# A change to a kernel

A Trainium2 kernel in raw Bass. Each change is traced through the code before it is run; then its result is given, and at the end why.

## The inputs

From the reference program:

~~~python
D_MODEL = 1024
BATCH = 1
SEQ = 512
DEPTH = 2
N_EVEN = (DEPTH + 1) // 2
N_ODD = DEPTH // 2
GLA_HEADS = 4
GLA_DK = 64
GLA_DV = 128
GLA_GATE_RANK = 16
GLA_GATE_TAU = 16.0
GLA_CHUNK = 64
DSA_HEADS = 4
DSA_HEAD_DIM = 128
IDX_HEADS = 8
IDX_DIM = 64
DSA_TOPK = 256
POOL_WINDOWS = (2, 4, 8, 16)
POOL_GROUPS = 4
POOL_CH = 128
SB_HEADS = 4
SB_HEAD_DIM = 128
BLOCK_Q = 128
ROPE_THETA = 10000.0
NORM_EPS = 1e-6
D_FF = ((8 * D_MODEL + 3 * 256 - 1) // (3 * 256)) * 256
AB_SPLITS = (GLA_HEADS * GLA_DK, GLA_HEADS * GLA_DK, GLA_HEADS * GLA_DV, GLA_GATE_RANK,
             GLA_HEADS * GLA_DV,
             DSA_HEADS * DSA_HEAD_DIM, DSA_HEADS * DSA_HEAD_DIM, DSA_HEADS * DSA_HEAD_DIM,
             IDX_HEADS * IDX_DIM, IDX_DIM, IDX_HEADS)
AB_IN = sum(AB_SPLITS)
D_MIX_AB = GLA_HEADS * GLA_DV + DSA_HEADS * DSA_HEAD_DIM
CD_SPLITS = (POOL_GROUPS * POOL_CH, SB_HEADS * SB_HEAD_DIM, SB_HEADS * SB_HEAD_DIM,
             SB_HEADS * SB_HEAD_DIM)
def setup_inputs(seed=0):
    out = dict(first_inputs(seed))
    for name, value in second_inputs(seed + 1).items():
        if name != "x":
            out[name + "_2"] = value
    return out
def setup_inputs(seed=0):
    import zlib
    import numpy as np
    out = dict(_drawn_inputs(seed))
    spreads = {}
    factors = {'gla_gate_b': 8.0,
     'gla_out_norm': 2.89,
     'dsa_q_norm': 8.0,
     'dsa_k_norm': 8.0,
     'sb_q_norm': 6.277,
     'sb_k_norm': 6.545,
     'diff_lambda_2': 6.458,
     'diff_subln_w_2': 7.854,
     'norm2_w_2': 3.494,
     'final_norm_w_2': 2.838}
    for name, (base, spread) in spreads.items():
        noise = np.random.default_rng([zlib.crc32(name.encode()), seed]).standard_normal(out[name].shape)
        drawn = base * np.exp(spread * noise) if base else spread * noise
        out[name] = __import__('jax').numpy.asarray(drawn.astype(out[name].dtype))
    for name, factor in factors.items():
        out[name] = (out[name] * factor).astype(out[name].dtype)
    return out
~~~

## The kernel

This version passes the check below. Parts that the changes do not touch are left out, as marked.

~~~python
import numpy as np
from contextlib import ExitStack
import concourse.bass as bass
from concourse import mybir
F32 = mybir.dt.float32
F32R = mybir.dt.float32r
I32 = mybir.dt.int32
ALU = mybir.AluOpType
ACT = mybir.ActivationFunctionType
AX = mybir.AxisListType.X
P = 128
D = 1024
KC = D // P
S = 512
NT = S // P
META = 16
SM = S + META
UNIT = 1024
RING = 4
DEPTH = 2
D_FF = 2816
FF = D_FF // P
# ... lines 23 to 30 left out
RH, RDV = 4, 256
FH, FHD = 8, 64
# ... lines 33 to 36 left out
NEG = -1.0e30
# ... lines 38 to 54 left out
ADA_UNITS = 4
ADA_FIRST = 2 * D // S
ADA_REST = 6
ADA_LATE = FF // 2 - 1
ADA_LAST = DEPTH * 6 * D // S - ADA_FIRST - ADA_REST - ADA_LATE
# ... lines 60 to 66 left out
REL_ENDS = REL_FIRST + (NT - 1) * IH // 2
LATE_TILES = [*(("qk", t) for t in (0, 4, 1, 5, 2, 6, 3, 7)), *(("gr", t) for t in range(4))]
# ... lines 69 to 79 stand in the diff
MIX_EARLY = 5
SQK_TILES = (0, 4, 1, 5, 2, 6, 3, 7)
# ... lines 82 to 87 left out
def build(nc, A, plan):
    ctx = ExitStack()
    with ctx:
        def sb(name, shape, dt=F32):
            return ctx.enter_context(nc.sbuf_tensor(name, shape, dt))
        sems = {}
        def sem(name):
            if name not in sems:
                sems[name] = ctx.enter_context(nc.semaphore(name))
            return sems[name]
# ... lines 98 to 101 left out
        full = [sem(f"full{b}") for b in range(8)]
        drained = [sem(f"drained{b}") for b in range(8)]
# ... lines 104 to 113 left out
        mod = sb("mod", [P, 2 * 48])
        coef = sb("coef", [P, KC])
        ones = sb("ones", [P, P])
        small_at = nc.sbuf_base
        small = sb("small", [P, 64])
# ... lines 119 to 121 left out
        cond = sb("cond", [P, KC])
# ... lines 123 to 126 left out
        ps = ctx.enter_context(nc.psum_tensor("ps", [P, 8, S], F32))
        late_w = [sq, rs]
# ... lines 129 to 149 left out
        TEMP, BIAS = (5, 7), (4, 7)
        NORMS = {st: n for n, st in enumerate(("n0", "f0", "n1", "f1", "n2", "f2", "nf"))}
        def C(name):
            return consts[:, _C[name][0]:_C[name][1]]
        def V(name, i=0, n=1):
            a = _V[name][0] + i
            return vecs[:, a:a + n]
# ... lines 157 to 175 left out
        G, _ = area(at0, ("gb", 2, S), ("gL", 2, S), ("eb", 2, S), ("QD", 2, S), ("KD", 2, S),
                    ("st", 2, NCH, P), ("ada_acc", S), ("ada_w", 2, S))
        T, _ = area(at0, ("P", 2, S), ("PT", 2, S))
# ... lines 179 to 188 left out
        GLOW = slice(SMALL_AT, SMALL_AT + GRANK)
        SMALL = slice(SMALL_AT, SMALL_AT + GRANK + IH)
        over_eb = G["eb"].rearrange("p a b -> p (a b)")
        kd_tm = over_eb.rearrange("p (a b) -> p a b", b=2 * P)
        QD, KD = G["QD"], G["KD"]
        SCORE = G["st"].rearrange("p a b c -> p (a b c)").rearrange("p (a b) -> p a b", b=S)
# ... lines 195 to 200 stand in the diff
            return L0["tabs"][:, TABLES[name], :]
        def mixed(k):
# ... lines 203 to 242 left out
        uses = {}
# ... lines 244 to 247 left out
        def ready(eng, name, i=None):
            b, k = uses[name]
            if name in by_unit:
                read, n, step = by_unit[name]
                eng.wait_ge(read, n if i is None else i * step + n)
            else:
                eng.wait_ge(full[b], full_count[name])
            return b
        def was_drained(eng, name, i=None):
            b, k = uses[name]
            eng.wait_ge(drained[b], k + 1 if i is None else i + (k + 1))
# ... lines 259 to 264 left out
        nuse = [0] * 8
        nfull = [0] * 8
        @block.tensor
        def _(pe):
            def claim(b, name, unit_ends=False):
                if nuse[b]:
                    pe.wait_ge(drained[b], nuse[b])
                uses[name] = (b, nuse[b])
                nuse[b] += 1
                if not unit_ends:
                    nfull[b] += 1
                    full_count[name] = nfull[b]
# ... lines 277 to 309 left out
                pe.wait_ge(sem("x_summed"), (KC - 1) * (NORMS[st] + 1))
                pe.matmul(ps[:, 6, :], ones[:, :], tail_sum, start=True, stop=False)
                pe.wait_ge(sem("x_squared"), KC * (NORMS[st] + 1))
                pe.matmul(ps[:, 6, :], ones[:, :], sq[:, 1, :], start=False, stop=True).then_inc(full[6], 1)
            def raw_tile(st, n, b, s, raw, shifted):
                if shifted:
                    bank = BIAS[n // 2]
# ... lines 317 to 319 left out
                        pe.wait_ge(sem("x_summed"), (KC - 1) * (NORMS[st] + 1))
                        pe.wait_ge(sem("shift_split"), shift_uses[st])
                    for k in range(KC):
                        for w in (uppers, lowers):
                            pe.matmul(ps[:, bank, 2 * (n % 2):2 * (n % 2) + 2], w[:, s, k * P:(k + 1) * P], shift_halves[:, k, :],
                                      start=k == 0 and w is uppers, stop=k == KC - 1 and w is lowers,
                                      skip_group_check=True)
# ... lines 327 to 373 left out
            def sb_after(hd, tiles, b):
# ... lines 375 to 377 left out
                for j in tiles:
                    w = S - j * P
                    mm = pe.matmul(ps[:, b, at:at + w], C("after"), L1["nl"][:, j, 0:w], start=True, stop=True,
                                   skip_group_check=True)
# ... lines 382 to 437 left out
            def tm_group(name, off, meta=None, first=4, between=None):
                for j in range(4):
# ... lines 440 to 442 left out
                    for kk in range(2):
# ... lines 444 to 457 left out
                        if meta is not None and k:
                            if k == 1:
                                claim(meta, (name, "m"), True)
                            for kc in (0, 1) if k == 1 else (k,):
                                half = slice(kc % 2 * S, (kc % 2 + 1) * S)
# ... lines 463 to 470 left out
            def column_sum(name, b, src, sem_in, count, n=S):
                claim(b, name)
                pe.wait_ge(sem_in, count)
                pe.matmul(ps[:, b, 0:n], ones[:, :], src, start=True, stop=True).then_inc(full[b], 1)
# ... lines 475 to 485 left out
            def bank_loop(n_iter, banks, names, per_result=1):
                base = {}
                for n, (b, name) in enumerate(zip(banks, names)):
                    uses[name] = (b, nuse[b])
                    u = loop["base"] + (n + 1) * per_result - 1
                    by_unit[name] = (emptied[u % RING], u // RING + 1, loop["step"])
                    base[b] = nuse[b]
                    nuse[b] += n_iter
# ... lines 494 to 508 stand in the diff
            for j in range(ADA_UNITS):
                for g in range(ADA_FIRST):
                    stream("ada_first", g * ADA_UNITS + j, 1)
                pe.wait_ge(sem(f"first_rows_filled{j}"), 32)
                for k in range(2 * j, 2 * j + 2):
                    for g in range(2):
                        mm = pe.matmul(ps[0:1, 4 + g, :], cond[:, k:k + 1], first_w[j * ADA_FIRST + 2 + g][:, k % 2, :],
                                       start=k == 0, stop=k == KC - 1)
                        if k == KC - 1:
                            mm.then_inc(full[4 + g], 1)
                if j == ADA_UNITS - 2:
                    claim(6, ("n0", "ss"))
                    pe.wait_ge(sem("x_summed"), KC - 1)
                    pe.matmul(ps[:, 6, :], ones[:, :], tail_sum, start=True, stop=True).then_inc(full[6], 1)
            claim(7, "ada_first")
            for g in range(2):
                pe.wait_ge(sem("first_made"), g + 1)
                for c in range(NT):
                    at = g * NT + c
                    pe.matmul(ps[:, 7, at:at + 1], first_acc[g][:, c * P:(c + 1) * P], ones[:, 0:1],
                              start=True, stop=True, skip_group_check=True)
            for g in range(2):
                was_drained(pe, ("ada_row", g))
                for c in range(NT):
                    at = (2 + g) * NT + c
# ... lines 534 to 545 stand in the diff
                take = bank_loop(FF // 2, range(4), [(st, "up", q) for q in range(4)])
                for q in range(4):
# ... lines 548 to 556 stand in the diff
                        s = slot(i, q)
                        for k in range(KC):
                            if q == 0:
# ... lines 560 to 568 stand in the diff
                    for k in range(KC):
                        mm = pe.matmul(ps[:, 6, 0:META], ones[:, :], sq[:, 0, k * META:(k + 1) * META],
                                       start=k == 0, stop=k == KC - 1)
                    mm.then_inc(full[6], 1)
                stream(f"w2_{layer}", 0, KC * FFU)
                slot = ring_loop(2, 4 * FFU)
                last_tile[st] = loop["base"] + (KC - 1) * FFU
                hidden = {FF - 2: (drained[1], nuse[1]), FF - 1: (drained[3], nuse[3])}
# ... lines 577 to 587 left out
                            mm.then_inc(emptied[s], 1)
                    mm.then_inc(emptied[s], 1)
# ... lines 590 to 599 stand in the diff
                            down_tile(i, q)
            def first_mix_out():
# ... lines 602 to 639 left out
            def first_pair():
                late = 3
                rows = slice(0, SMALL.stop)
# ... lines 643 to 666 left out
            def idx_swap(t):
                claim(7, ("qk_swap", t))
                pe.wait_ge(sem("idx_copied"), TURN_ORDER.index(t) + 1)
                pe.matmul(ps[:, 7, :], C("swap64"), L0["idx"][:, t - 8, :], start=True, stop=True).then_inc(full[7], 1)
            def gate_in():
# ... lines 672 to 674 left out
                for p in range(2):
                    claim((4, 7)[p], ("gz", p))
                    pe.matmul(ps[:, (4, 7)[p], :], gate_up[GLOW, p * P:(p + 1) * P], glow[GLOW, :],
                              start=True, stop=True).then_inc(full[(4, 7)[p]], 1)
                claim(6, "iw")
                for i in range(1, NT):
# ... lines 681 to 686 stand in the diff
                r = (hd % 2) * IDIM
                claim(b, ("rel", n))
                if n == 0:
                    was_drained(pe, ("qk_swap", 11))
                pe.matmul(ps[:, b, 0:(i + 1) * P], L0["idx"][r:r + IDIM, hd // 2, i * P:(i + 1) * P],
                          L0["idx"][r:r + IDIM, 4, 0:(i + 1) * P], start=True, stop=True).then_inc(full[b], 1)
            def idx_double():
# ... lines 694 to 697 left out
                for part, b in enumerate((0, 7)):
                    pe.matmul(ps[:, b, :], doubles[:, part * P:(part + 1) * P], L0["idx"][0:IDIM, 4, :],
                              start=True, stop=True).then_inc(full[b], 1)
# ... lines 701 to 703 left out
            idx_swap(9)
            fm_tile(("qk", 11), next_bank(), x_halves, halfway=lambda: idx_swap(10))
# ... lines 706 to 713 stand in the diff
            stream("ab", 1, 4)
            for v in range(4):
# ... lines 716 to 721 left out
            def state_transposes(p):
# ... lines 723 to 726 left out
                mm.then_inc(full[p], 1)
            def states(p):
                was_drained(pe, ("gv", NT - 1))
                was_drained(pe, ("kdT", p))
                for n in range(NCH - 1):
# ... lines 732 to 741 left out
                    if n >= NCH - 3:
                        mm.then_inc(full[5 + n % 2], 1)
            def gla_scores(head):
# ... lines 745 to 750 left out
                mm.then_inc(full[5], 1)
            def gla_outputs(head):
# ... lines 753 to 764 left out
                mm.then_inc(full[6], 1)
            def dsa_scores(n):
# ... lines 767 to 769 left out
                pe.matmul(ps[:, 0, 0:(i + 1) * P], L0["qk"][:, hd, i * P:(i + 1) * P],
                          L0["qk"][:, 4 + hd, 0:(i + 1) * P], start=True, stop=True).then_inc(full[0], 1)
            def dsa_transposes(n):
# ... lines 773 to 777 left out
                mm.then_inc(full[4], 1)
            def dsa_outputs(n):
# ... lines 780 to 785 left out
                mm.then_inc(full[4], 1)
            def qk_swap(x):
# ... lines 788 to 790 left out
                pe.matmul(ps[:, 7, :], C("swap128"), L0["qk"][:, t, :], start=True, stop=True).then_inc(full[7], 1)
            def late_part(h):
# ... lines 793 to 804 left out
                if h in ATT_AT:
                    gla_scores(ATT_AT.index(h))
# ... lines 807 to 810 left out
                if h % 2 and 0 <= h // 2 - 1 < len(QK_TILES):
                    x = h // 2 - 1
# ... lines 813 to 820 stand in the diff
                fm_tile((name, t), 2 + s % 2, x_halves, halfway=lambda: late_part(2 * s + 1))
            first_mix_out()
# ... lines 823 to 855 left out
            def ret_scores(n):
# ... lines 857 to 860 left out
                pe.matmul(ps[0:kp, n % 2, 0:S - q0], RET["rk"][:, hd, k0:k0 + kp], RET["rq"][:, hd, q0:S],
                          start=True, stop=True).then_inc(full[n % 2], 1)
            def ret_var(hd):
# ... lines 864 to 867 left out
                mm.then_inc(full[7], 1)
# ... lines 869 to 921 left out
            def diff_scores(n):
# ... lines 923 to 927 left out
                def rows(m):
# ... lines 929 to 966 left out
            def conv_piece(t, what):
                name, half = what
# ... lines 969 to 1066 left out
        def _(act):
            chain = [0]
            def link(ins):
                chain[0] += 1
                ins.then_inc(sem("act_chain"), 1)
                act.wait_ge(sem("act_chain"), chain[0])
            def f(out, in_, func, **kw):
                return act.activation(out, in_, func, **kw)
            def drain(ins, b):
                return ins.then_inc(drained[b], 1)
            def drain_link(ins, name):
                drain(ins, uses[name][0])
                was_drained(act, name)
# ... lines 1080 to 1098 left out
                    act.wait_ge(sem("x_summed"), (KC - 1) * n + k - 1)
                f(sq[:, k % 2, :], xres[:, k, :], ACT.Square).then_inc(sem("x_squared"), 1)
            def scale(st, k, weight):
# ... lines 1102 to 1106 left out
                f(ps[:, TEMP[k % 2], :], xres[:, k, :], ACT.Copy, scale=weight[:, k:k + 1]).then_inc(sem("x_scaled"), 1)
# ... lines 1108 to 1112 left out
            def late_load(unit, m):
                act.dma_start(late_w[m][:, :, :], A["ada_late"][unit, :, :, :]).then_inc(sem(f"late_filled{m}"), 16)
            def ffn(st):
                if st == "f0":
# ... lines 1117 to 1123 left out
                    for m in range(2):
                        act.wait_ge(sem(f"late_read{m}"), 2 * ADA_LATE)
# ... lines 1126 to 1129 left out
            def ffn_pass(st, i, late=0):
                for p in range(2):
# ... lines 1132 to 1136 left out
                    else:
                        b = ready(act, g, i)
                        act.wait_ge(drained[uses[u][0]], i + uses[u][1])
                        drain(f(gate[:, p, :], ps[:, b, :], ACT.Silu), b)
                    if p < late:
                        for m in range(2):
                            act.wait_ge(sem(f"late_read{m}"), i * 2 + (p + 1))
                            late_load(i * 4 + (2 * p + m + 2), m)
            def last_load(unit):
                act.dma_start(last_w[unit % 2], A["ada_late"][ADA_LATE * ADA_UNITS + unit, :, :, :])\
                    .then_inc(sem(f"last_filled{unit % 2}"), 16)
            def rest_load(n):
                if n >= ADA_REST * ADA_UNITS:
                    return
# ... lines 1151 to 1160 stand in the diff
            for k in range(KC):
                square("n0", None, k)
# ... lines 1163 to 1166 left out
            f(key[:, :, SMALL], extra[:, :, 0:GRANK + IH], ACT.Copy).then_inc(sem("unit_joined"), 1)
            for g in range(2):
                b = ready(act, ("ada_row", g))
                drain(f(first_row[g], ps[0:1, b, :], ACT.Copy), b)
            for k in range(KC):
# ... lines 1172 to 1175 left out
                f(x_hi[:, k, :], ps[:, FIRST_H[k % 2], :], ACT.Identity, bias=mod[:, k:k + 1]).then_inc(sem("first_upper"), 1)
# ... lines 1177 to 1179 left out
            f(L0["idx"][0:IDIM, 4, :], ps[0:IDIM, b, :], ACT.Copy).then_inc(sem("idx_copied"), 1)
            drain(f(glow[SMALL, :], ps[SMALL, b, :], ACT.Copy), b)
            for n, width in enumerate(("128", "64")):
# ... lines 1183 to 1186 left out
                f(sine, sine, ACT.Sin, scale=C("sign")[:, n:n + 1]).then_inc(sem("rope_tables"), 2)
            tables()
            def idx_copy(n):
                t = TURN_ORDER[n]
                b = ready(act, ("qk", t))
                f(L0["idx"][:, t - 8, :], ps[:, b, :], ACT.Copy).then_inc(sem("idx_copied"), 1)
            idx_copy(1)
            for p in range(2):
                b = ready(act, ("gz", p))
                f(G["gL"][:, p, :], ps[:, b, :], ACT.Abs, bias=V("gate_b", p)).then_inc(sem("gz_abs"), 1)
# ... lines 1197 to 1199 left out
            for p in range(2):
                act.wait_ge(sem("gz_abs"), p + 1)
                link(f(G["gL"][:, p, :], G["gL"][:, p, :], ACT.Exp, scale=-1.0))
                f(G["gL"][:, p, :], G["gL"][:, p, :], ACT.Ln, bias=one_col).then_inc(sem("gate_ln"), 1)
            def gla_exps(p):
# ... lines 1205 to 1209 left out
                f(G["eb"][:, p, :], G["eb"][:, p, :], ACT.Exp, scale=-1.0 / 16.0).then_inc(sem("gla_exps"), 1)
# ... lines 1211 to 1221 left out
            def token_out(name):
                for i in range(NT):
# ... lines 1224 to 1231 stand in the diff
                    for n in (2 * (m - REL_FIRST), 2 * (m - REL_FIRST) + 1):
                        rel_relu(n)
# ... lines 1234 to 1244 left out
            def gla_square(head):
# ... lines 1246 to 1250 left out
                drain_link(f(o, ps[:, b, :], ACT.Copy), ("go", head))
# ... lines 1252 to 1266 left out
            def dsa_exp(n):
                w = (STEPS[n][0] + 1) * P
                act.wait_ge(sem("dsa_max"), n + 1)
                f(T["P"][:, n % 2, 0:w], T["P"][:, n % 2, 0:w], ACT.Exp, bias=L0["stat"][:, n % 2, 0:1],
                  accum_out=L0["stat"][:, n % 2, 1:2]).then_inc(sem("dsa_exp"), 1)
            def dsa_pt(n):
# ... lines 1273 to 1276 left out
                drain(f(T["PT"][:, n % 2, 0:w], ps[:, b, 0:w], ACT.Copy), b)
            def dsa_out(n):
                i, hd = STEPS[n]
                b = ready(act, ("dsa_o", n))
                drain(f(mixed(GH + hd)[:, i * P:(i + 1) * P], ps[:, b, 0:P], ACT.Copy), b)
            for h in range(LATE_ENDS):
                if 0 <= h - OUTPUTS_AT < len(STEPS):
                    dsa_out(h - OUTPUTS_AT)
                if h == 0:
                    token_out("dv")
                    for p in range(2):
                        b = ready(act, ("kdT", p))
                        drain(f(kd_tm[:, :, p * P:(p + 1) * P], ps[:, b, :].rearrange("p (i c) -> p i c", c=P), ACT.Copy), b)
# ... lines 1290 to 1297 left out
                if h in GO_AT:
                    gla_square(GO_AT.index(h))
# ... lines 1300 to 1302 left out
                    dsa_exp(h - SCORES_AT)
                if h in GO_SUM_AT:
# ... lines 1305 to 1312 stand in the diff
                square("f0", "m0", k)
                scale("f0", k, coef)
            root("f0")
            ffn("f0")
            def late_scales(st, y, weight):
                for k in range(KC - 1):
                    if st == "n1" and k < ADA_LAST:
                        for n in range(ADA_UNITS * k, ADA_UNITS * (k + 1)):
                            act.wait_ge(sem(f"last_read{n % 2}"), n // 2 + 1)
# ... lines 1322 to 1324 left out
                if st == "n1":
                    was_drained(act, "late2")
# ... lines 1327 to 1524 left out
            def conv_copy(t, what):
                name, half = what
# ... lines 1527 to 1573 left out
        def _(pool):
# ... lines 1575 to 1585 left out
                pool.wait_ge(sem("x_squared"), k + 1)
                if k > 1:
                    pool.wait_ge(sem("x_summed"), k - 1)
                pool.tensor_tensor(tail_sum, sq[:, 0, :] if k == 1 else tail_sum, sq[:, k % 2, :], ALU.add)\
                    .then_inc(sem("x_summed"), 1)
            pool.wait_ge(sem("unit_joined"), 1)
            rest = n_ring % RING
# ... lines 1593 to 1598 left out
        def _(dve):
            chain = [0]
            def link(ins):
                chain[0] += 1
                ins.then_inc(sem("dve_chain"), 1)
                dve.wait_ge(sem("dve_chain"), chain[0])
            def drain(ins, b):
                return ins.then_inc(drained[b], 1)
            def drain_link(ins, name):
                drain(ins, uses[name][0])
                was_drained(dve, name)
            tt, stt, ts = dve.tensor_tensor, dve.scalar_tensor_tensor, dve.tensor_scalar
# ... lines 1611 to 1618 left out
            tt(lamp[:, 1:2], V("lam", 2)[0:FHD], V("lam", 3)[0:FHD], ALU.mult).then_inc(sem("lam_prod"), 1)
            dve.memset(small[:, 12:13], 0.0).then_inc(sem("small_ready"), 1)
# ... lines 1621 to 1628 left out
            def make_coef(weight, layer, part, halves=True):
# ... lines 1630 to 1636 left out
                dve.memset(small[:, 10:11], 0.0).then_inc(sem("coef_ready"), 1)
# ... lines 1638 to 1642 left out
            def sum_square(st, k):
                n = NORMS[st]
                part = ps[:, 4, :]
                dve.wait_ge(sem("x_squared"), KC * n + k + 1)
                v = sq[:, k % 2, :]
                if k == 0:
                    ins = dve.tensor_copy(part, v)
                else:
                    dve.wait_ge(sem("x_summed"), (KC - 1) * n + k)
                    ins = tt(part if k < KC - 2 else tail_sum, part, v, ALU.add)
                ins.then_inc(sem("x_summed"), 1)
            def residual(y, st, layer=None, part=0, raw=None, held=None, rs2=False, last=False):
# ... lines 1655 to 1663 stand in the diff
                    if k == KC - 1 and held is not None:
                        dve.wait_ge(emptied[held % RING], held // RING + 1)
# ... lines 1666 to 1683 left out
            def normalise(st, k, hi, lo, weight, shift=None):
# ... lines 1685 to 1691 left out
                if k == KC - 1:
                    drain_link(ins, (st, "ss"))
# ... lines 1694 to 1698 left out
                else:
                    link(ts(hi, h, shift[:, k:k + 1], None, ALU.add))
                    ins = stt(lo, h, shift[:, k:k + 1], hi.bitcast(F32), ALU.add, ALU.subtract)
                ins.then_inc(sem("x_normed"), 1)
            def bias_sum(st, p):
                name = (st, "bias", p)
# ... lines 1705 to 1753 stand in the diff
                    first_pass(st, False)
                    with dve.Fori(1, FF // 2) as i:
                        ffn_pass(st, i, False)
            def first_pass(st, late):
                layer = 0 if st == "f0" else 1
                shift = M(layer, 3, 0, KC)
                def pair(p):
# ... lines 1761 to 1769 left out
                    dve.memset(small[:, 11:12], 0.0).then_inc(sem(st + "_gate_scaled"), 1)
# ... lines 1771 to 1783 left out
                pair(0)
                for k in range(4, KC):
                    normalise(st, k, x_hi[:, k, :], x_lo[:, k, :], coef, shift)
                if late:
                    dve.wait_ge(sem("x_normed"), KC * (NORMS[st] + 1))
                    late_unit(0, 0)
                    late_unit(0, 1)
                pair(1)
                if late:
                    late_unit(0, 2)
                    late_unit(0, 3)
            def ffn_pass(st, i, late):
# ... lines 1796 to 1818 left out
            def angles(fr):
# ... lines 1820 to 1826 left out
                ts(r, r, 3.1415925, -3.1415925, ALU.min, ALU.max).then_inc(sem("angles"), 1)
# ... lines 1828 to 1833 left out
            for j in range(ADA_UNITS):
                dve.wait_ge(sem(f"first_sums_filled{j}"), 32)
                for k in range(2 * j, 2 * j + 2):
                    for g in range(2):
                        acc, w, ck = ps[:, g, :], first_w[j * ADA_FIRST + g][:, k % 2, :], cond[:, k:k + 1]
# ... lines 1839 to 1848 left out
            drain_link(tt(first_mod, ps[:, b, 0:ADA_FIRST * NT], V("ada_b", 0, ADA_FIRST * NT), ALU.add), "ada_first")
# ... lines 1850 to 1859 left out
            def first_lower(k):
                dve.wait_ge(sem("first_upper"), k + 1)
                stt(x_lo[:, k, :], ps[:, FIRST_H[k % 2], :], mod[:, k:k + 1], x_hi[:, k, :].bitcast(F32), ALU.add, ALU.subtract)\
# ... lines 1863 to 1865 left out
            for k in range(KC):
                if k + 1 < KC:
                    first_scaled(k + 1)
# ... lines 1869 to 1875 stand in the diff
                tile, swapped = ps[:, uses[("qk", t)][0], :], ps[:, b, :]
                drain_link(tt(v, tile, tab("cos64"), ALU.mult), ("qk", t))
# ... lines 1878 to 1887 left out
            def gla_diffs(p):
# ... lines 1889 to 1892 left out
                link(dve.tensor_tensor_scan(bv, C("chunk_carry"), G["gb"][:, p, :], 0.0, ALU.mult, ALU.add))
                tt(G["eb"][:, p, :].rearrange("p (n c) -> p n c", c=GCH), b3,
                   b3[:, :, GCH // 2 - 1:GCH // 2].broadcast_to((P, NCH, GCH)), ALU.subtract)
                tt(KD[:, p, :].rearrange("p (n c) -> p n c", c=GCH),
                   b3[:, :, GCH - 1:GCH].broadcast_to((P, NCH, GCH)), b3, ALU.subtract).then_inc(sem("gla_diffs"), 1)
# ... lines 1898 to 1904 left out
            for p in range(2):
                b = ready(dve, ("gz", p))
                dve.wait_ge(sem("gz_abs"), p + 1)
                drain(ts(G["gb"][:, p, :], ps[:, b, :], V("gate_b", p), 0.0, ALU.add, ALU.min), b)
# ... lines 1909 to 1984 left out
            def gla_norm(head):
                dve.wait_ge(sem("go_rs"), head + 1)
                o = mixed(head)
                stt(o, o, V("gla_out"), rs[:, 1, :], ALU.mult, ALU.mult).then_inc(sem("gla_normed"), 1)
            def gate_sum(t):
                v = rs[:, 0, :]
                dve.wait_ge(sem("gr_log"), t + 1)
                stt(v, ps[:, uses[("gr", t)][0], :], 0.0, v, ALU.min, ALU.subtract).then_inc(sem("gr_sum"), 1)
            def gate_out(t):
                dve.wait_ge(sem("gla_gate"), t + 1)
                drain_link(tt(L0["gr"][:, t, :], ps[:, uses[("gr", t)][0], :], rs[:, 0, :], ALU.mult), ("gr", t))
# ... lines 1996 to 2004 left out
            def dsa_front(n):
# ... lines 2006 to 2010 left out
                drain_link(stt(T["P"][:, n % 2, 0:w], ps[:, b, 0:w], HEAD_SCALE, KEEP[i][:, 0:w],
# ... lines 2012 to 2020 left out
            def qk_scale(x):
# ... lines 2022 to 2024 left out
                drain(stt(L0["qk"][:, t, :], ps[:, b, :], V("dsa_q" if t < 4 else "dsa_k"), rs[:, 0, :], ALU.mult, ALU.mult), b)
            for h in range(LATE_ENDS + 1):
# ... lines 2027 to 2032 left out
                if h in KV_AT:
                    kv_scan(KV_AT.index(h))
                if h in ATT_AT:
# ... lines 2036 to 2041 stand in the diff
                    was_drained(dve, ("dsa_o", h - OUTPUTS_AT - 1))
                    mix_split(GH + (h - OUTPUTS_AT) // NT - 1)
                t = h // 2 - 1 - len(QK_TILES)
                if 0 <= t < 4:
                    (gate_out if h % 2 else gate_sum)(t)
                if h in (21, 25):
                    for head in range((h - 21) // 2, (h - 21) // 2 + 2):
# ... lines 2049 to 2061 stand in the diff
            residual("f0", "n1", 0, 5, raw=lambda k: (late_hi[:, k, :], late_lo[:, k, :]), held=last_tile["f0"], last=True)
            x_chunk(dve, "f0", KC - 1)
            dve.memset(L1["u"][:, :, 0:META], 0.0)
# ... lines 2065 to 2076 left out
            def sqk_scale(x):
# ... lines 2078 to 2080 left out
                drain(stt(L1["qk"][:, t, :], ps[:, b, :], sbq_s if t < 4 else V("sb_k"), rs[:, x % 2, :], ALU.mult, ALU.mult), b)
# ... lines 2082 to 2100 left out
            def sb_parts(hd):
                for n, j in enumerate(reversed(range(NT))):
# ... lines 2103 to 2110 left out
                    tt(L1["nl"][:, j, 0:P], L1["nl"][:, j, 0:P], C("strict"), ALU.mult).then_inc(sem("sb_nl"), 1)
# ... lines 2112 to 2180 left out
            def centred_values(g):
                def tile(i):
                    b = ready(dve, (("rv", g), i))
                    rows = slice(0, META) if i == "m" else slice(0, P)
                    means = value_sums[g][rows, NT if i == "m" else i, :]
                    return b, ps[rows, b, :].rearrange("p (a b) -> p a b", b=RDV), means
                for i in ("m", 0, 1, 2, 3):
# ... lines 2188 to 2197 left out
                    shape = (v.shape[0], 2, RDV)
# ... lines 2199 to 2257 left out
            for m in range(2):
                rows = slice(m * FHD, (m + 1) * FHD)
# ... lines 2260 to 2298 left out
            def conv_part(t, what):
                name, half = what
# ... lines 2301 to 2337 left out
            dve.memset(small[:, 10:11], 0.0).then_inc(sem("coef_ready"), 1)
# ... lines 2339 to 2357 left out
            for k in range(KC):
                stt(hbuf[:, k, 0:S], xres[:, k, :], V("final", k), rs[:, 0, :], ALU.mult, ALU.mult)\
                    .then_inc(sem("x_out"), 1)
def _fm(w, n0, n1):
    w = w[:, n0:n1]
    return w.reshape(KC, P, -1, P).transpose(2, 1, 0, 3).reshape(-1, P, UNIT)
# ... lines 2364 to 2369 stand in the diff
    t = np.zeros((KC, P, n * 8, P), w.dtype)
    t[:, :, :f] = w.reshape(f, P, KC, P).transpose(2, 1, 0, 3)
    return t.reshape(KC, P, n, UNIT).transpose(0, 2, 1, 3).reshape(-1, P, UNIT)
def _pairs(a, b):
    return np.stack([a, b], 1).reshape(-1, P, UNIT)
def _cols(v):
    return np.asarray(v).reshape(-1, P).T
def _consts():
# ... lines 2378 to 2385 left out
    parts = [eye, eye[(i + 64) % P], eye[(i // 64) * 64 + (i % 64 + 32) % 64], np.where(c <= r, 0.0, NEG),
# ... lines 2387 to 2394 left out
def kernel(**a):
# ... lines 2396 to 2435 left out
    arrays = {
        "vecs": np.ascontiguousarray(vecs), "consts": consts, "tables2": tables2,
        "x": np.ascontiguousarray(a["x"][0].T.reshape(KC, P, S).transpose(1, 0, 2)),
        "meta": np.ascontiguousarray(a["meta_tokens_2"].T.reshape(KC, P, META).transpose(1, 0, 2)),
        "positions": np.ascontiguousarray(a["positions"]),
# ... lines 2441 to 2448 stand in the diff
    A = {k: nc.dram_tensor(f"in_{k}", v.shape, mybir.dt.from_np(v.dtype), kind="ExternalInput").ap()
         for k, v in arrays.items()}
    A["stream"] = nc.dram_tensor("in_stream", (n_units, P, UNIT), F32, kind="ExternalInput").ap()
    A["out"] = nc.dram_tensor("out_0", (P, KC, S), F32, kind="ExternalOutput").ap()
# ... lines 2453 to 2460 left out
~~~

## The check

Each version is built for the chip and then run in the instruction-level simulator with its race detector on. The run must end, and the outputs must be finite and agree with the reference within bounds. A version can fail by a data race, a semaphore race, a deadlock, NaN or inf, wrong values, a read of memory that it has not written, or a refusal by the build. The simulator fills memory that was never written with NaN and refuses most reads of bytes that still belong to an earlier tile.

## Change 1, to the kernel above

~~~diff
--- before.py
+++ after.py
@@ -69,11 +69,10 @@
 QK_TILES = [t for name, t in LATE_TILES if name == "qk"]
 ATT_AT, GO_AT, GO_SUM_AT = (9, 13, 17, 20), (11, 15, 19, 23), (12, 16, 20, 24)
 KV_AT = (3, 5)
-REST_SUM_AT = (9, 13, 17, 21)
+REST_SUM_AT = 22
 STEPS = [(i, hd) for hd in range(DH) for i in range(NT)]
 SCORES_AT, TRANSPOSES_AT, OUTPUTS_AT = 8, 10, 11
 REST_AT = 4
-REST_FIRST_AT = (3, 7)
 ROUNDS_AT = REL_FIRST + 3
 LATE_ENDS = OUTPUTS_AT + NT * DH
 MIX_ORDER = (4, 5, 0, 1, 6, 2, 3, 7)
@@ -195,6 +194,9 @@
         glow = L0["att"].rearrange("p a b -> p (a b)")
         TABLES = {"cos128": 0, "sin128": 1, "cos64": 2, "sin64": 3}
         rest_w = [gate, G["ada_w"]]
+        rest_parts = G["ada_acc"][:, 0:2 * ADA_REST * NT].rearrange("p (a b) -> p a b", a=2)
+        late_cols = (ADA_LATE + ADA_LAST) * NT
+        late_parts = C("chunk_carry")[:, 0:2 * late_cols].rearrange("p (a b) -> p a b", a=2)
         last_w = [big[:, TAIL + n * UNIT:TAIL + (n + 1) * UNIT].rearrange("p (a b) -> p a b", b=S) for n in (1, 2)]
         KEEP = [C("tri_bias"), L0["keep1"], L0["idx"][:, 0, :], L0["idx"][:, 1, :]]
         def tab(name):
@@ -494,15 +496,27 @@
                 def take(i, b):
                     pe.wait_ge(drained[b], i + base[b])
                 return take
-            def ada_sum(kind, g, result, out):
-                pe.wait_ge(sem(kind + "_read1"), 2 * g + 2)
-                for c in range(NT):
-                    mm = pe.matmul(out[:, c:c + 1], result[:, c * P:(c + 1) * P], ones[:, 0:1],
-                                   start=True, stop=True, skip_group_check=True)
-                mm.then_inc(sem(kind + "_summed"), 1)
-            def rest_sum(g, b):
-                claim(b, ("ada", g), True)
-                ada_sum("rest", g, G["ada_acc"], ps[:, b, 0:NT])
+            def spread_cond(x, b):
+                claim(b, ("cond", x))
+                for half in range(2):
+                    rows = slice(half * P // 2, (half + 1) * P // 2)
+                    for c in range(NT):
+                        k = half * NT + c
+                        mm = pe.matmul(ps[rows, b, c * P:(c + 1) * P], cond[:, k:k + 1].broadcast_to((P, P // 2)),
+                                       C("ident"), start=True, stop=True, skip_group_check=True)
+                mm.then_inc(full[b], 1)
+            def fold_parts(name, b, parts):
+                claim(b, name)
+                n = parts.shape[-1]
+                for q in range(2):
+                    rows = slice(q * P // 2, (q + 1) * P // 2)
+                    pe.matmul(ps[rows, b, 0:n], C("ident")[:, rows], parts[:, q, :], start=True, stop=False)
+                    mm = pe.matmul(ps[rows, b, 0:n], C("swap128")[:, rows], parts[:, q, :], start=False, stop=True)
+                mm.then_inc(full[b], 1)
+            def rest_fold():
+                for m in range(2):
+                    pe.wait_ge(sem(f"rest_read{m}"), ADA_REST * ADA_UNITS // 2)
+                fold_parts("rest", 6, rest_parts)
             for g in range(2):
                 claim(4 + g, ("ada_row", g))
             pe.wait_ge(sem("cond_ready"), 1)
@@ -534,12 +548,6 @@
                     mm = pe.matmul(ps[:, 7, at:at + 1], first_row[g][:, c * P:(c + 1) * P], ones[0:1, 0:1],
                                    start=True, stop=True, skip_group_check=True)
             mm.then_inc(full[7], 1)
-            def late_sum(i):
-                pe.wait_ge(sem("late_read1"), i * 2 + 2)
-                for c in range(NT):
-                    mm = pe.matmul(ps[:, 7, bass.ds(i * NT + c, 1)], C("chunk_carry")[:, c * P:(c + 1) * P],
-                                   ones[:, 0:1], start=True, stop=True, skip_group_check=True)
-                mm.then_inc(sem("late_sum_free"), 1)
             def ffn(st, layer):
                 stream(f"w1_{layer}", 0, 2 * FF)
                 slot = ring_loop(FF // 2, 4)
@@ -548,9 +556,7 @@
                     take(0, q)
                     raw_tile(st, q, q, slot(0, q), lambda k: (raw_hi[:, k, :], raw_lo[:, k, :]), True)
                 if layer == 0:
-                    late_bank = nuse[7]
-                    uses["late"] = (7, late_bank)
-                    nuse[7] += 1
+                    spread_cond(2, 4)
                 with pe.Fori(1, FF // 2) as i:
                     for q in range(4):
                         take(i, q)
@@ -560,9 +566,10 @@
                                 normed(st, k)
                             mm = products(ps[:, q, :], s, k, x_hi[:, k, :], x_lo[:, k, :], k == 0, k == KC - 1)
                         mm.then_inc(emptied[s], 1)
-                    if layer == 0:
-                        pe.wait_ge(drained[7], late_bank)
-                        late_sum(i - 1)
+                if layer == 0:
+                    for m in range(2):
+                        pe.wait_ge(sem(f"late_read{m}"), ADA_LATE * ADA_UNITS // 2)
+                    fold_parts("late", 7, late_parts[:, :, 0:ADA_LATE * NT])
                 if layer == 1:
                     claim(6, "meta_ss")
                     pe.wait_ge(sem("meta_squared"), 1)
@@ -590,10 +597,10 @@
                 if layer == 0:
                     for n in range(KC):
                         down_tile(n // 4, n % 4)
-                        if 1 <= n <= ADA_LAST:
-                            if n == 1:
-                                claim(7, "late2", True)
-                            ada_sum("last", n - 1, C("chunk_carry"), ps[:, 7, (n - 1) * NT:n * NT])
+                        if n == ADA_LAST:
+                            for m in range(2):
+                                pe.wait_ge(sem(f"last_read{m}"), ADA_LAST * ADA_UNITS // 2)
+                            fold_parts("late2", 7, late_parts[:, :, ADA_LATE * NT:])
                 else:
                     with pe.Fori(0, 2) as i:
                         for q in range(4):
@@ -681,6 +688,7 @@
                     mm = pe.transpose(ps[:, 6, (i - 1) * 32:(i - 1) * 32 + GRANK + IH],
                                       glow[SMALL, i * P:(i + 1) * P], C("ident")[SMALL, SMALL])
                 mm.then_inc(full[6], 1)
+                spread_cond(0, 5)
             def rel_product(n):
                 i, hd = n // IH + 1, n % IH
                 b = n % 2
@@ -706,8 +714,6 @@
             def early_part(m):
                 if m == 1:
                     idx_swap(11)
-                elif m in REST_FIRST_AT:
-                    rest_sum(REST_FIRST_AT.index(m), 6)
                 if REL_FIRST <= m < REL_ENDS:
                     for n in (2 * (m - REL_FIRST), 2 * (m - REL_FIRST) + 1):
                         rel_product(n)
@@ -813,8 +819,10 @@
                     column_sum(("qk_ss", QK_TILES[x]), 7, sq[:, 0, :], sem("qk_squared"), x + 1)
                 elif h % 2 == 0 and 0 <= h // 2 - 2 < len(QK_TILES):
                     qk_swap(h // 2 - 2)
-                if h in REST_SUM_AT:
-                    rest_sum(2 + REST_SUM_AT.index(h), 6)
+                if h == REST_AT - 2:
+                    spread_cond(1, 1)
+                if h == REST_SUM_AT:
+                    rest_fold()
             for s, (name, t) in enumerate(LATE_TILES):
                 stream("ab", {"qk": 18, "gr": 5}[name] + t, 1)
                 late_part(2 * s)
@@ -1151,10 +1159,6 @@
                 if n >= 2:
                     act.wait_ge(sem(f"rest_read{n % 2}"), n // 2)
                 act.dma_start(rest_w[n % 2][:, :, :], A["ada_rest"][n, :, :, :]).then_inc(sem(f"rest_filled{n % 2}"), 16)
-            def rest_out(g):
-                b = uses[("ada", g)][0]
-                act.wait_ge(sem("rest_summed"), g + 1)
-                drain(f(mod[:, (ADA_FIRST + g) * NT:(ADA_FIRST + g + 1) * NT], ps[:, b, 0:NT], ACT.Copy), b)
             act.wait_ge(sem("small_ready"), 1)
             act.wait_ge(sem("x_loaded"), 16)
             tables()
@@ -1224,8 +1228,6 @@
                     b = ready(act, (name, i))
                     drain(f(L0[name][:, i, :], ps[:, b, :], ACT.Copy), b)
             for m in range(2 * (4 + 4 + 4)):
-                if m in REST_FIRST_AT:
-                    rest_out(REST_FIRST_AT.index(m))
                 if 1 <= m <= 6:
                     rest_load(3 + m)
                 if REL_FIRST <= m < REL_ENDS:
@@ -1305,8 +1307,6 @@
                     gla_rstd(GO_SUM_AT.index(h))
                 if h % 2 and 0 <= h // 2 - 1 < len(QK_TILES):
                     qk_rstd(h // 2 - 1)
-                if h in REST_SUM_AT:
-                    rest_out(2 + REST_SUM_AT.index(h))
                 if h > REST_AT:
                     rest_load(10 + h - REST_AT - 1)
             for k in range(KC):
@@ -1655,9 +1655,12 @@
                 for k in range(KC):
                     if last and k < ADA_LAST:
                         for n in range(ADA_UNITS * k, ADA_UNITS * (k + 1)):
-                            ada_unit("last", n, 5)
+                            ins = ada_unit("last", n, 4)
+                        if k == ADA_LAST - 1:
+                            dve.wait_ge(sem("last_read1"), ADA_LAST * ADA_UNITS // 2)
+                            dve.memset(small[:, 11:12], 0.0).then_inc(drained[4], 1)
                     if last and k == ADA_LAST + 1:
-                        dve.wait_ge(sem("last_summed"), ADA_LAST)
+                        ready(dve, "late2")
                         a = 2 * 48 - ADA_LAST * NT
                         drain_link(tt(mod[:, a:2 * 48], ps[:, 7, 0:ADA_LAST * NT], V("ada_b", a, ADA_LAST * NT), ALU.add),
                                    "late2")
@@ -1705,49 +1708,29 @@
                 columns = ps[:, BIAS[p], 0:4].rearrange("p (a b) -> p a b", b=2)
                 drain_link(dve.tensor_reduce(first_bias[:, 2 * p:2 * p + 2], columns, AX, ALU.add), name)
             def ada_unit(kind, n, bank):
-                w, out = (rest_w[n % 2], G["ada_acc"]) if kind == "rest" else (last_w[n % 2], C("chunk_carry"))
-                acc = ps[:, bank, :]
-                read = sem(f"{kind}_read{n % 2}")
+                rest = kind == "rest"
+                w = (rest_w if rest else last_w)[n % 2]
+                column = n if rest else ADA_LATE * NT + n
+                parts = (rest_parts if rest else late_parts)[:, :, column]
                 dve.wait_ge(sem(f"{kind}_filled{n % 2}"), 16 * (n // 2 + 1))
-                for kk in range(2):
-                    c = 2 * (n % ADA_UNITS) + kk
-                    ck = cond[:, c:c + 1]
-                    if c == 0:
-                        ins = ts(acc, w[:, kk, :], ck, None, ALU.mult)
-                    elif c < KC - 1:
-                        ins = stt(acc, w[:, kk, :], ck, acc, ALU.mult, ALU.add)
-                    else:
-                        if n >= ADA_UNITS:
-                            dve.wait_ge(sem(kind + "_summed"), n // ADA_UNITS)
-                        ins = stt(out, w[:, kk, :], ck, acc, ALU.mult, ALU.add)
-                    if kk == 0:
-                        link(ins)
-                    else:
-                        ins.then_inc(read, 1)
-                        dve.wait_ge(read, n // 2 + 1)
+                for q in range(2):
+                    ins = cond_product(w[:, q, :], bank, parts[:, q:q + 1])
+                ins.then_inc(sem(f"{kind}_read{n % 2}"), 1)
+                return ins
+            def cond_product(w, bank, part):
+                return dve.tensor_tensor_reduce(w, w, ps[:, bank, :], 1.0, 0.0, ALU.mult, ALU.add, accum_out=part)
             def late_unit(i, j):
                 m = j % 2
-                acc = ps[:, 5, :]
-                w = late_w[m]
+                if i == j == 0:
+                    ready(dve, ("cond", 2))
                 dve.wait_ge(sem(f"late_filled{m}"), i * 32 + 16 * (j // 2 + 1))
-                for kk in range(2):
-                    n = 2 * j + kk
-                    ck = cond[:, n:n + 1]
-                    if n == 0:
-                        ins = ts(acc, w[:, kk, :], ck, None, ALU.mult)
-                    else:
-                        dve.wait_ge(sem("late_half") if kk else sem(f"late_read{1 - m}"),
-                                    i * (ADA_UNITS if kk else 2) + (j + 1 if kk else (j - 1) // 2 + 1))
-                        last = n == 2 * ADA_UNITS - 1
-                        if last:
-                            dve.wait_ge(sem("late_sum_free"), i + 1)
-                        ins = stt(C("chunk_carry") if last else acc, w[:, kk, :], ck, acc, ALU.mult, ALU.add)
-                    ins.then_inc(sem(f"late_read{m}") if kk else sem("late_half"), 1)
+                for q in range(2):
+                    ins = cond_product(late_w[m][:, q, :], 4, late_parts[:, q, i * ADA_UNITS + j:i * ADA_UNITS + j + 1])
+                ins.then_inc(sem(f"late_read{m}"), 1)
             def ffn(st):
                 if st == "f0":
-                    dve.memset(C("chunk_carry"), 0.0).then_inc(sem("late_sum_free"), 1)
                     first_pass(st, True)
-                    with dve.Fori(1, ADA_LATE) as i:
+                    for i in range(1, ADA_LATE):
                         ffn_pass(st, i, True)
                     ffn_pass(st, ADA_LATE, False)
                 else:
@@ -1869,7 +1852,18 @@
                 first_lower(k)
             dve.wait_ge(sem("x_normed"), KC)
             def rest_unit(n):
-                ada_unit("rest", n, 5 if n < 2 * ADA_UNITS else 1)
+                x = 0 if n < 2 * ADA_UNITS else 1
+                bank = (5, 1)[x]
+                if n in (0, 2 * ADA_UNITS):
+                    ready(dve, ("cond", x))
+                ada_unit("rest", n, bank)
+                if n in (2 * ADA_UNITS - 1, ADA_REST * ADA_UNITS - 1):
+                    dve.wait_ge(sem("rest_read1"), (n + 1) // 2)
+                    dve.memset(small[:, 11:12], 0.0).then_inc(drained[bank], 1)
+            def rest_mod():
+                b = ready(dve, "rest")
+                drain_link(tt(mod[:, ADA_FIRST * NT:(ADA_FIRST + ADA_REST) * NT], ps[:, b, 0:ADA_REST * NT],
+                              V("ada_b", ADA_FIRST * NT, ADA_REST * NT), ALU.add), "rest")
             def idx_rotate(t):
                 v = L0["idx"][:, t - 8, :]
                 b = ready(dve, ("qk_swap", t))
@@ -2036,6 +2030,8 @@
                     gla_mask(ATT_AT.index(h))
                 if h - 1 in GO_SUM_AT:
                     gla_norm(GO_SUM_AT.index(h - 1))
+                if h == REST_SUM_AT:
+                    rest_mod()
                 if 2 * ADA_UNITS <= 2 * ADA_UNITS + h - REST_AT < ADA_REST * ADA_UNITS:
                     rest_unit(2 * ADA_UNITS + h - REST_AT)
                 if h - OUTPUTS_AT >= NT and (h - OUTPUTS_AT) % NT == 0:
@@ -2049,13 +2045,10 @@
                         gla_out(head)
                 if h % 2 and 0 <= h // 2 - 1 < len(QK_TILES):
                     qk_scale(h // 2 - 1)
-            was_drained(dve, ("ada", ADA_REST - 1))
-            rest = mod[:, ADA_FIRST * NT:(ADA_FIRST + ADA_REST) * NT]
-            link(tt(rest, rest, V("ada_b", ADA_FIRST * NT, ADA_REST * NT), ALU.add))
             make_coef(V("ffn_norm", 0, KC), 0, 3)
             residual("m0", "f0", 0, 2, raw=lambda k: (raw_hi[:, k, :], raw_lo[:, k, :]))
             ffn("f0")
-            dve.wait_ge(sem("late_sum_free"), ADA_LATE + 1)
+            ready(dve, "late")
             first = (ADA_FIRST + ADA_REST) * NT
             drain_link(tt(mod[:, first:first + ADA_LATE * NT], ps[:, 7, 0:ADA_LATE * NT], V("ada_b", first, ADA_LATE * NT), ALU.add), "late")
             make_coef(V("mix_norm", KC, KC), 1, 0)
@@ -2364,6 +2357,8 @@
 def _tm(w, n0, n1):
     w = w[:, n0:n1]
     return w.reshape(4, 2, P, -1, S).transpose(3, 0, 2, 1, 4).reshape(-1, P, UNIT)
+def _by_feature(w):
+    return w.reshape(2, S, -1, 2, P // 2).transpose(2, 0, 4, 3, 1).reshape(-1, P, 2, S)
 def _deep(w):
     f = w.shape[0] // P
     n = -(-f // 8)
@@ -2441,8 +2436,7 @@
         "gate_up": np.ascontiguousarray(a["gla_gate_up"][0]),
         "pool_w": np.ascontiguousarray(a["pool_w"][0].transpose(1, 0, 2)),
     }
-    ada_rest = np.concatenate([_tm(a["ada_w"][0], 2 * D, 6 * D), _tm(a["ada_w"][1], 0, 6 * D)])
-    ada_rest = np.ascontiguousarray(ada_rest.reshape(-1, P, 2, S))
+    ada_rest = np.ascontiguousarray(_by_feature(np.concatenate([a["ada_w"][0][:, 2 * D:], a["ada_w"][1]], 1)))
     arrays["ada_rest"], arrays["ada_late"] = ada_rest[:ADA_REST * ADA_UNITS], ada_rest[ADA_REST * ADA_UNITS:]
     nc = bacc.Bacc("TRN2", target_bir_lowering=False, num_devices=1)
     n_units = N_UNITS
~~~

### Trace

1. Hunks in order.
 - Constants: `REST_SUM_AT` becomes 22 and `REST_FIRST_AT` goes.
 - Views: `rest_parts` lies over `G["ada_acc"]`, `late_parts` over `C("chunk_carry")`.
 - PE: `ada_sum`/`rest_sum`/`late_sum` go; `spread_cond`, `fold_parts`, `rest_fold` arrive. Conditioning is spread into bank 5 (gate_in), bank 1 (h = 2) and bank 4 (ffn f0). Folds go to bank 6 ("rest") and bank 7 ("late", "late2").
 - ACT: `rest_out` goes.
 - DVE: `ada_unit`/`late_unit` use `tensor_tensor_reduce`, and "last" moves from bank 5 to bank 4. `memset` releases are added on `drained[5]`, `drained[1]`, `drained[4]`; `rest_mod` is added; the late Fori becomes a Python loop.
 - Host: `_by_feature` replaces `_tm`.

2. Counts. ADA_FIRST = 4, ADA_REST = 6, ADA_LATE = 10, ADA_LAST = 24 - 4 - 6 - 10 = 4. Units are 24 + 40 + 16 = 80, and the weights are 10240 columns / 128 = 80. `rest_parts` takes 2*24 = 48 columns and `late_parts` 2*56 = 112; both fit 512.

3. Is the algebra right? `_by_feature` gives w[u][half*64+f, q, s] = W[half*512+s, u*128+q*64+f]. `spread_cond` puts cond[j, half*4+c] on rows of that half at column c*128+j, which is feature half*512+s. Each reduce therefore makes half a dot product. In `fold_parts`, q = 0 gives rows 0..63 as parts[m] + parts[m+64]; q = 1 gives rows 64..127 as parts[m] + parts[m-64]. Feature u*128+p lands in column u, the order `mod` wants. This closes.

4. Accumulation bits: the two q groups write rows 0..63 and 64..127, hence different quadrants. The Trainium skill's PSUM page says `first_mm` clears bank x written quadrants only, so neither group disturbs the other. Spread matmuls never accumulate.

5. Operands: the reduce takes w from SBUF and one bank from PSUM, within the one-PSUM-input rule. It writes w in place. Each w is refilled only after `rest_read`, `late_read` or `last_read`, incremented by the q = 1 instruction. `late_w = [sq, rs]` is returned after `late_read{m}` reaches 2*ADA_LATE = 20: 10 passes x 2 units per m. The fold waits 10*4//2 = 20, so it meets the last write.

6. Rest. Units 8..23 run at h = 4..19; the spread into bank 1 is at h = 2. Release follows n = 23 with `rest_read1` >= 12. The fold at h = 22 needs 12 on each semaphore, already reachable, and `rest_mod` follows. For bank 5, release follows n = 7 with `rest_read1` >= 4. The early call sites of `rest_unit` are left out; nothing printed makes a cycle.

7. Late. PE claims bank 4 after all four raw tiles; the bias 0 use is drained by `bias_sum` in `pair(0)`, before `late_unit(0, 0)` waits `ready(dve, ("cond", 2))`. Bias 1 sits in bank 7 and is not needed by the spread. Loads in pass i wait `i * 2 + (p + 1)`, unchanged. Does i as a Python integer break `ffn_pass`? The existing call with ADA_LATE already passes one. No cycle. The "late" fold claims bank 7 after bias 1.

8. Last, progress. PE folds at n == 4, waiting `last_read` 8 on both. DVE does units 0..3, 4..7, 8..11, 12..15 at k = 0..3 and needs `late2` only at k = 5. Tiles 0..4 exist by then, so no deadlock.

9. Who else writes bank 4 while cond stands there? The spread happens in the first pass of f0, and the bank is released after unit 15 at k = 3 of `residual("f0", "n1", ..., last=True)`. DVE's `sum_square` has `part = ps[:, 4, :]`: at k == 0 `dve.tensor_copy(part, v)`, then `tt(part ..., part, v, ALU.add)` up to k = 5. This scratch use takes no claim and waits on nothing in `drained[4]`. The old units used bank 5, so that scratch did not meet them.

10. Can `sum_square("n1", 0)` fall after unit 15? Its call is in left-out lines. ACT's `late_scales("n1")` goes through k in step with the last units: for k < 4 it waits `last_read{n%2}` for n = 4k..4k+3, evidently around the `last_load`s that refill the two buffers. A square at k > 1 waits `x_summed` >= (KC-1)*n + k - 1. If the squares stand in that loop, as its shape suggests (the body is left out), square 2 waits for sum 0, while unit 14's load, after `last_read0` = 7, is issued in ACT's k = 3 trip. Unit 14 would then depend on sum 0, so sum 0 lies before the release. The two `sq` slots also call for sums interleaved with the chunks.

11. Run it: k = 0, units 0..3 read bank 4 correctly and chunk 0 is updated. Sum 0 then copies sq[:, 0, :] into all of `ps[:, 4, :]` and increments `x_summed`. The following group of units reads `ps[:, bank, :]` with bank = 4. Its only wait is `last_filled`, whose DMA was issued on the earlier `last_read`, not on `x_summed`. The writer and the reader are both DVE. The Trainium skill's VectorE page says DRAIN does not make a same-engine read after write safe without a semaphore. The printed lines hold no wait on that latest `x_summed` before the read. It is an unordered read after write, and the value read is a sum of squares, not conditioning.

12. Does anything restore cond? `spread_cond(2, 4)` is issued once. Even if ordered, the later units' dot products, and so the last modulation columns, would be wrong though finite.

13. Weighing: layout, folds, counts and releases close. Bank 4 is held for cond across a loop whose own norm scratch is bank 4. The forecast is that the race detector meets the unordered DVE write and read of bank 4 first, with wrong modulation values as the second outcome if a left-out wait orders them. The call site of `sum_square` and the body of `late_scales` are the remaining uncertainty.

Verdict before the run: it fails with a data race (chance of passing: 22 in 100).

### Result

The version failed with a data race.

~~~text
RaceCondition: Single-core race (core 0)
READ(ps) without proper synchronization with prior op WRITE(ps) which is DVE instruction #793, but this READ is only synchronized with DVE instructions through #792.
Prior Instruction I-11933 : DVE TensorCopy wait:S[x_squared]>=17 out=[dt.float32@ps_set+2048:[[4096, 128], [1, 512]]] in=[dt.float32@sq_set:[[1024, 128], [1, 512]]]  update:S[x_summed]++1
Current Instruction I-11935 : DVE TENSOR_TENSOR_REDUCE wait:S[last_filled0]>=48 out=[dt.float32@big_set+31872:[[34816, 128], [1, 512]], dt.float32@consts_set+940:[[1476, 128], [56, 1]]] in=[dt.float32@big_set+31872:[[34816, 128], [1, 512]], dt.float32@ps_set+2048:[[4096, 128], [1, 512]], 0, 1] isa_opcode=174 verify=True op_name=TENSOR_TENSOR_REDUCE rd1_en=True subdim=0 shape=CustomDveShape.TTSS imm2=0.0 row=1 perf_max=0 stateful=False 
~~~

## Trying a fix

Steps 9 to 11 found it: I-11933 is sum 0 of `sum_square`, writing bank 4 (`ps_set+2048`); I-11935 is unit 4 (`last_filled0` >= 48), reading it as conditioning. `ada_unit("last", n, 4)` sets it off. A wait alone would leave the sum there, so the spread needs another bank: 5.

~~~diff
--- before.py
+++ after.py
@@ -557,5 +557,6 @@
                     raw_tile(st, q, q, slot(0, q), lambda k: (raw_hi[:, k, :], raw_lo[:, k, :]), True)
                 if layer == 0:
-                    spread_cond(2, 4)
+                    pe.wait_ge(sem("x_normed"), KC * (NORMS[st] + 1))
+                    spread_cond(2, 5)
                 with pe.Fori(1, FF // 2) as i:
                     for q in range(4):
@@ -1656,8 +1657,8 @@
                     if last and k < ADA_LAST:
                         for n in range(ADA_UNITS * k, ADA_UNITS * (k + 1)):
-                            ins = ada_unit("last", n, 4)
+                            ins = ada_unit("last", n, 5)
                         if k == ADA_LAST - 1:
                             dve.wait_ge(sem("last_read1"), ADA_LAST * ADA_UNITS // 2)
-                            dve.memset(small[:, 11:12], 0.0).then_inc(drained[4], 1)
+                            dve.memset(small[:, 11:12], 0.0).then_inc(drained[5], 1)
                     if last and k == ADA_LAST + 1:
                         ready(dve, "late2")
@@ -1726,5 +1727,5 @@
                 dve.wait_ge(sem(f"late_filled{m}"), i * 32 + 16 * (j // 2 + 1))
                 for q in range(2):
-                    ins = cond_product(late_w[m][:, q, :], 4, late_parts[:, q, i * ADA_UNITS + j:i * ADA_UNITS + j + 1])
+                    ins = cond_product(late_w[m][:, q, :], 5, late_parts[:, q, i * ADA_UNITS + j:i * ADA_UNITS + j + 1])
                 ins.then_inc(sem(f"late_read{m}"), 1)
             def ffn(st):
~~~

Claim, reads and release move together to bank 5, where the old late and last units accumulated beside the same norm scratch. Bank 5 is also `TEMP[0]`, unclaimed, so the `x_normed` wait holds the spread until f0 is normalised; the raw tiles that this needs come earlier. ACT's n1 scales likely follow `late2`. Conditioning now has to survive between unit groups as well, so a left-out use of bank 5 there is the main risk. Chance of passing: 83 in 100.

The patched version passed the check.

The run confirms that cond can stay in bank 5 through unit 15 with the sums in bank 4; the patched version was not run on a chip. The patch cures the fault. It also adds an ordering: PE now enters the f0 loop only after all eight chunks are normalised. The new `x_normed` wait was not tested alone, and that the n1 scales follow `late2` remains a guess at left-out lines.

## Why change 1 failed

The deciding rule is that a value held in a bank needs every other writer kept out until its last read, and a claim keeps out only writers that wait on the bank's drain count. `part` is norm scratch without a claim. Before the change the "last" units used bank 5, apart from it. The ordering rule is in the message and in the Trainium skill's VectorE page. A chip is harmed: even an ordered read gives squares instead of cond.

The trace in hindsight. Step 9 decided it, by setting `part = ps[:, 4, :]` against the cond held in bank 4; step 11 named the pair that the message reports. Step 10 placed sum 0 before the release by inference from the left-out body of `late_scales` and an unprinted call site; the message confirms it. Step 7's order of the bias drain before `late_unit(0, 0)` rested on the left-out body of `pair`. The wrong values of step 12 were not run; the patched version does not have that fault, since its late and last units read bank 5.

To carry over. When a change turns a PSUM bank from a short accumulator into a value held across a loop, look for every direct `ps[:, bank, :]` use, on any engine, that may run while the value is held, since scratch taken without a claim is not stopped by the bank's drain count unless its engine waits on that count.
